# A change to a kernel

A Trainium2 kernel in raw Bass. Each change is traced through the code before it is run; then its result is given, and at the end why.

## The inputs

From the reference program:

~~~python
D_MODEL = 2048
BATCH = 1
SEQ = 256
DEPTH = 1
N_Q_HEADS = 16
N_KV_HEADS = 4
Q_GROUP = N_Q_HEADS // N_KV_HEADS
HEAD_DIM = 128
WINDOW = 128
BLOCK = 128
ATTN_WIDTH = N_Q_HEADS * HEAD_DIM
KV_WIDTH = N_KV_HEADS * HEAD_DIM
SSM_WIDTH = D_MODEL // 2
SSM_GROUP = 16
SSM_GROUPS = SSM_WIDTH // SSM_GROUP
SSM_STATE = 64
DT_MIN = 1e-3
DT_MAX = 1e-1
PEER_HEADS = 8
N_KEYS = 128
N_EXPERTS = N_KEYS * N_KEYS
PEER_QDIM = 256
PEER_HALF = PEER_QDIM // 2
PEER_TOPK = 16
PEER_TOKEN_BLOCK = 128
RMS_EPS = 1e-6
IN_WIDTH = ATTN_WIDTH + 2 * KV_WIDTH + SSM_WIDTH + 2 * D_MODEL
IN_SPLITS = (ATTN_WIDTH, ATTN_WIDTH + KV_WIDTH, ATTN_WIDTH + 2 * KV_WIDTH,
             ATTN_WIDTH + 2 * KV_WIDTH + SSM_WIDTH,
             ATTN_WIDTH + 2 * KV_WIDTH + SSM_WIDTH + D_MODEL)
MIX_WIDTH = D_MODEL
ATTN_WIDTH_2 = MIX_WIDTH // 2
REC_WIDTH = MIX_WIDTH - ATTN_WIDTH_2
N_ATTN_HEADS = 8
V_HEAD_DIM = ATTN_WIDTH_2 // N_ATTN_HEADS
QK_NOPE_DIM = 128
QK_ROPE_DIM = 64
Q_BLOCK = 128
def setup_inputs(seed=0):
    out = dict(first_inputs(seed))
    for name, value in second_inputs(seed + 1).items():
        if name != "x":
            out[name + "_2"] = value
    return out
def setup_inputs(seed=0):
    import zlib
    import numpy as np
    out = dict(_drawn_inputs(seed))
    spreads = {}
    factors = {'mix_norm_g': 3.569,
     'q_norm_g': 6.414,
     'k_norm_g': 6.442,
     'attn_sink': 3.943,
     'ssm_a_re': 64.0,
     'q_norm_g_2': 2.703,
     'k_head_norm_g_2': 2.68,
     'b_rgate_2': 6.192,
     'b_igate_2': 2.901,
     'ffn_norm_g_2': 7.547,
     'ssm_b_re': 2.902,
     'ssm_b_im': 2.893,
     'ssm_c_re': 2.805,
     'ssm_c_im': 2.923,
     'ffn_norm_g': 4.398,
     'conv_b_2': 3.257,
     'attn_out_norm_g_2': 2.903,
     'rec_out_norm_g_2': 2.909}
    for name, (base, spread) in spreads.items():
        noise = np.random.default_rng([zlib.crc32(name.encode()), seed]).standard_normal(out[name].shape)
        drawn = base * np.exp(spread * noise) if base else spread * noise
        out[name] = __import__('jax').numpy.asarray(drawn.astype(out[name].dtype))
    for name, factor in factors.items():
        out[name] = (out[name] * factor).astype(out[name].dtype)
    return out
~~~

## The kernel

This version passes the check below. Parts that the changes do not touch are left out, as marked.

~~~python
from contextlib import ExitStack
import numpy as np
import concourse.bass as bass
from concourse import mybir
F32 = mybir.dt.float32
I32 = mybir.dt.int32
U32 = mybir.dt.uint32
ALU = mybir.AluOpType
ACT = mybir.ActivationFunctionType
AX = mybir.AxisListType.X
ds = bass.ds
P = 128
T = 256
NT = T // P
D = 2048
KD = D // P
# ... lines 17 to 28 left out
NKEY, TOPK, PH = 128, 16, 8
UNITS = NT * PH
TOK_G = P // TOPK
GRP = P // TOK_G
RING = 8
GATHERS = 2 * UNITS * TOPK
DENSE = 32
# ... lines 36 to 51 left out
CHUNKS = 2 * PH
# ... lines 53 to 59 left out
QUERY_ORDER = [(0, 0), (1, 0)] + [(half, hd) for half in range(2) for hd in range(1, PH)]
# ... lines 61 to 69 left out
class Steps:
# ... lines 71 to 75 left out
        return self.n
    def wait(self, upto=None):
        upto = self.n if upto is None else upto
        if upto:
            self.eng.wait_ge(self.sem, upto)
    def link(self, ins):
        self.add(ins)
        self.wait()
    def clear(self):
# ... lines 85 to 94 stand in the diff
    u, g = divmod(n - 2, GRP)
    return 2 * u + g // 8 if u > 0 and g % 8 == 7 and 2 * u + g // 8 < UNITS else None
GATE_T = 8
GATE_N = P // GATE_T
GATE_AT = {101 + 2 * i: i for i in range(GATE_N)} | {136 + 2 * i: GATE_N + i for i in range(GATE_N)}
FIRST_UP = 169
NORM_2 = 269
def gate_batch_at(n):
    return GATE_AT.get(n)
def up_part_at(n):
    return min(max(n - FIRST_UP, 0) * 4 // 3, 4 * DENSE)
def two_blocks(nc, a, out):
    ctx = ExitStack()
    with ctx:
# ... lines 109 to 114 left out
        xs = sb("xs", NT * D)
        hs = sb("hs", NT * D)
# ... lines 117 to 159 left out
        squares_ready = sem("squares_summed")
# ... lines 161 to 221 left out
        stage_ready = sem("indices_ready")
        spread_ready = sem("indices_spread")
        turned = sem("indices_turned")
        stage_t_ready = sem("indices_by_row_ready")
        row_full = [sem(f"row_full{b}") for b in range(RING)]
        dots_done = sem("expert_dots")
        up_used = sem("up_rows_used")
        gelu_ready = sem("gelu_ready")
        wrep_ready = sem("weights_spread")
        v_done = sem("weights_turned")
        stat_ready = sem("weight_blocks_ready")
# ... lines 233 to 238 left out
        du_evac = sem("dense_up_evacuated")
# ... lines 240 to 282 left out
        gain = sc[:, 0:D]
        def cut(base, sizes):
            at, res = base, []
# ... lines 286 to 324 left out
        key_n = big[:, 12288:14336].rearrange("p (h s c) -> p h s c", h=PH, s=2)
        kscore = wring[:, 8192:12288]
        dense_w = wring[:, 0:DENSE * T].rearrange("p (r n) -> p r n", r=DENSE)
        sdn = wring[:, 12288:16384].rearrange("p (b c) -> p b c", b=2)
        sup = wring[:, 12288:16384].rearrange("p (b r c) -> p b r c", b=2, r=4)
        hot_b = wring[:, 8192:8192 + GATE_T * P].rearrange("p (n c) -> p n c", n=GATE_T)
        gate_sb = wring[:, 9472:9984]
        hot_a = wring[:, 9216:9216 + GATE_T * DENSE].rearrange("p (n c) -> p n c", n=GATE_T)
        (rW2, rCA, rCB, rV, rIF, rTP, rPF, rIU, rPU, rP2, rIX, rIM, rGT, rSS, rAC, rGE, rWT, rWR, rDI2, rUI, rGM, rTM,
         rSL, rBL, rDO, rON, rTR, rCH, rRW, rRC, rHT, rKF, rKU, rFL) = cut(0, [256, 256, 256, 32, 32, 32, 32, 32, 16, 32, 16, 16, 32, 8, 32, 32, 16, 128, 256, 256,
                                  256, 768, 768, 1024, 2048, 128, 128, 1, 128, 4, DENSE, DENSE, DENSE, 16])
# ... lines 336 to 338 left out
        d_idx, u_idx, gate_m = usub(rDI2), usub(rUI), sub(rGM)
        tok_sel = sub(rTM).rearrange("p (t a n) -> p t a n", t=NT, a=3)
        selT = sub(rSL).rearrange("p (t a n) -> p t a n", t=NT, a=3)
        keyT = [w.rearrange("p (j c) -> p j c", j=PH) for w in (wring[:, 14336:15360], sub(rBL))]
        pqT = sub(rSL).rearrange("p (k n) -> p k n", k=3)
        w_blocks = sub(rBL).rearrange("p (b g c) -> p b g c", b=2, g=GRP)
# ... lines 345 to 347 left out
        score_of = kscore.rearrange("p (t h s c) -> p t h s c", t=NT, h=PH, s=2)
        first_scores = kscore.rearrange("p (t h s c) -> p t h s c", t=NT, h=PH, s=2)[:, :, :, 0, :]
        squares = wring[:, 12288:14336].rearrange("p (t h c) -> p t h c", t=NT, h=PH)
# ... lines 351 to 407 left out
        def _(sp):
# ... lines 409 to 442 left out
            def query_weights(r_pq, w):
                for i in range(CHUNKS):
# ... lines 445 to 447 left out
                    sp.dma_start(wslot[:, b, :], w[half * PH + hd]).then_inc(wfull[b], 16)
            query_weights(R_PQ, a["peer_w_query"])
            def dense_experts(layer, r_pq, down_t, up_t):
                sp.wait_ge(pop_dve, 5 * layer + 5)
                for r in range(DENSE):
                    b, n = r % 2, layer * DENSE + r
# ... lines 454 to 459 left out
                for m in range(DENSE):
                    b, n = m % 2, layer * DENSE + m
                    if m < 2:
                        sp.wait_ge(sdn_used, (layer + 1) * DENSE)
                    else:
                        sp.wait_ge(sup_used, n - 1)
                    for j in range(4):
                        c, r = divmod(4 * m + j, DENSE)
# ... lines 468 to 470 left out
                sp.wait_ge(sup_used, DENSE * (layer + 1))
# ... lines 472 to 499 left out
        def _(pool):
# ... lines 501 to 506 left out
            st.add(pool.affine_select(out=ident, in_=ident, compare_op=ALU.not_equal, fill=1.0, base=0,
                                      pattern=[[-1, P]], channel_multiplier=1))
            st.link(pool.iota(iota_t, pattern=[[1, T]], base=0, channel_multiplier=0,
# ... lines 510 to 530 left out
            st.link(pool.iota(dist, pattern=[[P, NT], [-1, T]], base=0, channel_multiplier=1,
                              allow_small_or_imprecise_dtypes=True))
            pool.sem_inc(dist_ready, 1)
            pool.wait_ge(dist_ready, 2)
            for sign in (1, -1):
                st.link(pool.affine_select(out=dist, in_=dist, compare_op=ALU.is_ge, fill=HUGE, base=WINDOW,
                                           pattern=[[-sign * P, NT], [sign, T]], channel_multiplier=-sign))
            pool.sem_inc(dist_ready, 1)
            def slot_free(layer, m):
                if m == 6:
                    pool.wait_ge(keys_evac, 4 * (layer + 1))
# ... lines 542 to 555 stand in the diff
                    out=gslot[:, m % RING, :], out_offset=None, in_=table[0],
                    in_offset=bass.IndirectOffsetOnAxis(ap=index, axis=0),
                    bounds_check=NKEY * NKEY - 1, oob_is_err=False).then_inc(row_full[m % RING], 16)
            def popularity_constants(layer):
                pool.wait_ge(h_ready, 2 * (layer + 1))
                st.add(pool.memset(ones_m, 1.0))
                st.add(pool.memset(below, 1.0))
                st.link(pool.iota(chan, pattern=[[0, 1]], base=0, channel_multiplier=1,
                                  allow_small_or_imprecise_dtypes=True))
                st.link(pool.affine_select(out=below, in_=below, compare_op=ALU.is_gt, fill=0.0, base=0,
                                           pattern=[[-1, P]], channel_multiplier=1))
# ... lines 567 to 584 stand in the diff
            for i in range(ROPE // 2):
                st.add(pool.memset(inv_freq[:, i:i + 1], float(
                    np.float32(ROPE_THETA) ** np.float32(-i / np.float32(ROPE // 2)))))
            st.wait()
            pool.sem_inc(consts_ready, 1)
            pool.wait_ge(c_msq, 2)
            st.link(pool.memset(causal, 0.0))
            for lo in (0, 2 * P):
                st.link(pool.affine_select(out=causal[:, lo:lo + P], in_=causal[:, lo:lo + P], compare_op=ALU.is_ge,
                                           fill=-HUGE, base=0, pattern=[[-1, P]], channel_multiplier=1))
# ... lines 595 to 598 left out
        def _(pe):
            def dense_slot(b, r, lhs, used, kt=KD, w_cols=512):
                g, per = b // 4, kt // KS
                if b % per == 0 and used is not None:
# ... lines 603 to 612 left out
            def dense_slot_T(b, r, rhs, used):
                g = b // 4
                if b % 4 == 0 and used is not None:
# ... lines 616 to 637 left out
            def scaled_tile(m, t, kk):
                n = batches[0]
                pe.wait_ge(diag_ready, 2 * m + t + 1)
                if n >= 2:
                    pe.wait_ge(tb_evac, n - 1)
                for j in range(4):
                    c = (kk * 4 + j) * P
                    mm = pe.matmul(tb[n % 2][:, j * P:(j + 1) * P], x[:, t, c:c + P], h[:, t, 0:P], start=True,
                                   stop=True)
                mm.then_inc(tb_filled, 1)
                batches[0] += 1
            def slots_by_tile(bs, r, lhs, used, kt, bank):
                pe.wait_ge(pair_evac[bank // 2], used)
                for t in range(NT):
                    for b in bs:
# ... lines 653 to 660 left out
                        elif t:
# ... lines 662 to 670 left out
            for kk in range(4):
                scaled_tile(0, 0, kk)
            scaled_tile(0, 1, 0)
            scaled_tile(0, 1, 1)
            for b in range(SLOTS):
# ... lines 676 to 678 left out
                if b < 2:
                    scaled_tile(0, 1, b + 2)
# ... lines 681 to 707 left out
            def ssm_tile(k):
                at = (0, 3, 5, 6, 7)
                slots = [divmod(7 * k + i, SLOTS) for i in range(7)]
# ... lines 711 to 827 left out
            def seven_products(n, aT):
                a_, b_, c_, d_ = dense_bank
                for name in RAW_ORDER[n]:
# ... lines 831 to 839 left out
                    elif name == "p2":
# ... lines 841 to 865 left out
            for kk in range(4):
                scaled_tile(1, 0, kk)
            def turn_keys(layer, n):
# ... lines 869 to 872 left out
                for j in range(4):
                    i = n * 4 + j
                    tr = pe.transpose(tb[n % 2][:, j * P:(j + 1) * P], key_n[:, i % PH, i // PH, :], ident)
# ... lines 876 to 886 left out
            def sum_squares(layer, part):
                pe.wait_ge(pop_dve, 5 * layer + part + 1)
                for t in range(NT):
                    for hd in range(4 * part, 4 * part + 4):
                        mm = pe.matmul(tb[0][:, 0:P], ones_m, squares[:, t, hd, :], start=(part == t == hd == 0),
                                       stop=(part == t == 1 and hd == PH - 1))
# ... lines 893 to 897 left out
            def list_product(layer):
                pe.wait_ge(pop_dve, 5 * layer + 4)
                pe.matmul(tb[1][:, P:P + DENSE], ones_m, sub(rHT), start=True, stop=True).then_inc(pop_pe, 1)
            def turn_early(n):
                pe.wait_ge(spread_ready, n + 1)
                pe.matmul(tb[0][:, 256:256 + GRP], sub(rCA)[:, 0:P], tok_div, start=True, stop=True).then_inc(turned, 1)
            def query_chunk(layer, r_pq, b_pq, i):
# ... lines 905 to 907 left out
                for part in range(4):
# ... lines 909 to 915 left out
                    if i == 0 and part < 2:
                        scaled_tile(2 * layer + 1, 1, part + 2)
                    elif i == 0:
# ... lines 919 to 921 left out
                    elif i == 1 and part < 2:
                        turn_keys(layer, part + 2)
                    elif part == (2 if i == 1 else 0):
                        key_scores(layer, b_pq, i - 1)
                    elif (i, part) == (6, 1):
# ... lines 927 to 929 left out
                    elif (i, part) == (9, 2):
                        sum_squares(layer, 1)
                    elif (i, part) == (10, 1):
                        turn_sums(layer)
                    elif (i, part) == (10, 3):
                        list_product(layer)
                    elif i in (12, 14) and part == 2:
                        turn_early(layer * UNITS + i // 2 - 6)
            def peer_scores(layer, r_pq, b_pq):
                scaled_tile(2 * layer + 1, 1, 0)
                scaled_tile(2 * layer + 1, 1, 1)
# ... lines 941 to 944 left out
            def down_quarter(layer, i):
                r, part = divmod(i, 4)
                bank = dense_out[r // 2 % 2]
                if part == 0:
                    pe.wait_ge(sdn_full[r % 2], 16 * (layer * (DENSE // 2) + r // 2 + 1))
                    if r % 2 == 0 and r >= 4:
                        pe.wait_ge(dd_evac, layer * (DENSE // 2) + r // 2 - 1)
                for k in range(4 * part, 4 * part + 4):
                    mm = pe.matmul(bank[:, (r % 2) * T:(r % 2 + 1) * T], sdn[:, r % 2, k * P:(k + 1) * P], hT[:, k, :],
                                   start=(k == 0), stop=(k == KD - 1), skip_group_check=True)
                if part == 3:
                    mm.then_inc(sdn_used, 1)
            def up_part(layer, i):
                c, r = divmod(i, DENSE)
                m = i // 4
                if i == 0:
                    pe.wait_ge(dd_evac, (layer + 1) * (DENSE // 2))
                    pe.wait_ge(gate_evac, (layer + 1) * GRP)
                if r == 0 and c:
                    pe.wait_ge(du_evac, 8 * layer + 2 * c)
                if r % 4 == 0:
                    pe.wait_ge(sup_full[m % 2], 64 * (layer * (DENSE // 2) + m // 2 + 1))
                for t in range(NT):
                    mm = pe.matmul(dense_out[t][:, :], dense_w[:, r, t * P:(t + 1) * P], sup[:, m % 2, r % 4, :],
                                   start=(r == 0), stop=(r == DENSE - 1))
                if r % 4 == 3:
                    mm.then_inc(sup_used, 1)
            def turn_indices(n):
                pe.wait_ge(spread_ready, n + 1)
                pe.matmul(turn_bank[:, 0:GRP], sub(rCA)[:, 0:P], tok_div, start=True, stop=True).then_inc(turned, 1)
            def turn_weights(n):
                pe.wait_ge(wrep_ready, n + 1)
                pe.matmul(turn_bank[:, GRP:2 * GRP], sub(rWR), tok_div, start=True, stop=True).then_inc(v_done, 1)
            def turn_selections(layer, t):
                pe.wait_ge(stage_t_ready, layer * UNITS + (t + 1) * PH)
                if t:
                    pe.wait_ge(gate_evac, layer * GRP + GRP // 2)
                for j in range(3):
                    tr = pe.transpose(gate_bank[:, j * P:(j + 1) * P], tok_sel[:, t, j, :], ident)
                tr.then_inc(sel_done, 1)
            def dense_gates(layer, hb):
                n, bank = layer * NT * GATE_N + hb, dense_out[hb // 2 % 2]
                pe.wait_ge(hot_ready, 2 * n + 2)
                if hb == 0:
                    pe.wait_ge(dd_evac, (layer + 1) * (DENSE // 2))
                if hb % GATE_N == 0:
                    pe.wait_ge(sel_ready, 2 * (layer * NT + hb // GATE_N + 1))
                if hb % 2 == 0 and n >= 4:
                    pe.wait_ge(gate_copied, n // 2 - 1)
                for j in range(GATE_T):
                    q, col = j % 4, (hb % 2 * 2 + j // 4) * P
                    mm = pe.matmul(bank[32 * q:32 * q + 32, col:col + P], hot_a[:, j, :], hot_b[:, j, :], start=True,
                                   stop=True, skip_group_check=True)
                mm.then_inc(hot_mm, 1)
            def turn_gates(layer, b):
                n = layer * GRP + b
                pe.wait_ge(gate_copied, n + 1)
                if n:
                    pe.wait_ge(gate_evac, n)
                for j in range(4):
                    tr = pe.transpose(gate_bank[:, j * P:(j + 1) * P], gate_sb[:, j * P:(j + 1) * P], ident)
                tr.then_inc(gate_done, 1)
            def row_sums(layer, u, g):
                m, j = up_place(u, g), g // 4
                if g == 0:
                    pe.wait_ge(stat_ready, layer * UNITS + u + 1)
                if u == PH and g % 4 == 0:
                    pe.wait_ge(acc_used, 32 * layer + 4 * (j + 1))
                pe.wait_ge(row_full[m % RING], 16 * (layer * (GATHERS // RING) + m // RING + 1))
                for q in range(4):
                    mm = pe.matmul(acc_bank[j][32 * q:32 * q + 32, :], w_blocks[:, u % 2, g, :],
                                   gslot[:, m % RING, q * 512:(q + 1) * 512], start=(u % PH == 0 and g % 4 == 0),
                                   stop=(u % PH == PH - 1 and g % 4 == 3), skip_group_check=True)
                mm.then_inc(up_used, 1)
            def expert_products(layer):
                base = layer * UNITS
# ... lines 1021 to 1050 stand in the diff
                pe.wait_ge(gates_loaded, 32)
                pe.wait_ge(xc_ready, 1)
                for hh in range(NH2):
                    if hh >= 2:
                        pe.wait_ge(gate_act, 2 * (hh - 1))
                    for g in range(2):
                        mm = pe.matmul(mb[hh % 2][:, g * T:(g + 1) * T], w_gates[:, g, hh, :], xcT[:, hh, :],
                                       start=(g == 0), stop=True, skip_group_check=True)
                    mm.then_inc(gate_mm, 1)
# ... lines 1060 to 1074 left out
            for kk in range(4):
                scaled_tile(2, 1, kk)
# ... lines 1077 to 1162 left out
            for c in range(4):
                for s in slots_by_tile(range(2 * c, 2 * c + 2), R_WO2 + 1, hT, 2 * B_WO2 + 4 + (c // 2) * 2, 8,
                                       2 * (c % 2)):
                    if c == 3 and s == 0:
                        for kk in range(4):
                            scaled_tile(3, 0, kk)
# ... lines 1169 to 1171 left out
        def _(act):
            st = Steps(act, acs)
            batches = [0]
            def norm_rms(m):
                for t in range(NT):
# ... lines 1177 to 1179 left out
                    else:
                        act.wait_ge(squares_ready, 2 * m + t + (m == 0))
                    act.activation(stat[:, 4 + t:5 + t], stat[:, t:t + 1], ACT.Sqrt, scale=1.0 / D,
# ... lines 1183 to 1233 left out
            def ssm_tile(k):
                done_after = {0: 1, 1: 3, 2: 3, 3: 5, 4: 5, 5: 7, 6: 7}
                ends = [divmod(7 * k + i, SLOTS) + (done_after[i],) for i in range(7) if (7 * k + i) % 4 == 3]
# ... lines 1237 to 1239 left out
                for s in range(8):
# ... lines 1241 to 1243 left out
                    if k * 8 + s + 1 < 8 * SSM_K:
                        raw_phase(*divmod(k * 8 + s + 1, 8))
# ... lines 1246 to 1262 left out
            def gate_sigmoid(col):
                for t in range(NT):
                    act.activation(proj[:, t, col:col + D], proj[:, t, col:col + D], ACT.Sigmoid).then_inc(gate_sig, 1)
# ... lines 1266 to 1317 left out
            def peer_head(layer, g, keys, r_pq):
# ... lines 1319 to 1326 left out
                for i in range(CHUNKS):
# ... lines 1328 to 1337 left out
                    if i in (3, 13):
                        peer_soft(layer * UNITS + i // 8, i // 8)
            def dense_gelu(layer, p):
                act.wait_ge(sdn_used, layer * DENSE + 2 * p + 2)
                act.activation(dense_w[:, 2 * p:2 * p + 2, :].rearrange("p r n -> p (r n)"), dense_out[p % 2][:, :],
                               ACT.Gelu).then_inc(dd_evac, 1)
            def second_one_hots(layer, hb):
                n = layer * NT * GATE_N + hb
                t, c = hb // GATE_N, hb % GATE_N * GATE_T
                if hb % GATE_N == 0:
# ... lines 1348 to 1350 left out
                i2, gate, minus = ([row[:, c + i:c + i + 1] for i in range(GATE_T)]
                                   for row in (selT[:, t, 1], selT[:, t, 2], tok_sel[:, t, 0]))
                for i in range(GATE_T):
                    ins = act.activation(hot_b[:, i, :], iota_t[:, 0:P], ACT.Abs, scale=-1.0, bias=i2[i])
                st.link(ins)
                for i in range(GATE_T):
                    ins = act.activation(hot_b[:, i, :], hot_b[:, i, :], ACT.Relu, scale=minus[i], bias=gate[i])
                ins.then_inc(hot_ready, 1)
            def copy_gates(layer, b):
                n = layer * GRP + b
# ... lines 1361 to 1364 left out
            def row_gelu(n, b):
                act.wait_ge(dots_done, (n + 1) * TOPK)
                act.activation(sub(rGE)[:, b * TOPK:(b + 1) * TOPK], sub(rAC)[:, b * TOPK:(b + 1) * TOPK],
                               ACT.Gelu).then_inc(gelu_ready, 1)
            def peer_units(layer):
                base = layer * UNITS
                for u in range(UNITS):
                    for k in range(TOPK):
                        n, ahead = u * TOPK + k, 2 * u + k // 8
                        if k % 8 == 4 and u and ahead < UNITS:
                            peer_soft(base + ahead, ahead % 2)
                        for p in range(max(quarter_at(n - 2), 0) // 8, max(quarter_at(n - 1), 0) // 8):
                            dense_gelu(layer, p)
                        if gate_batch_at(n) is not None and gate_batch_at(n) % 2:
                            copy_gates(layer, gate_batch_at(n) // 2)
                        if gate_batch_at(n + 1) is not None:
                            second_one_hots(layer, gate_batch_at(n + 1))
# ... lines 1382 to 1503 left out
        def _(v):
# ... lines 1505 to 1515 left out
            def squares_of(t, lo, hi):
                return v.tensor_tensor_reduce(h[:, t, lo:hi], x[:, t, lo:hi], x[:, t, lo:hi], 1.0, 0.0, ALU.mult, ALU.add,
                                              stat[:, t:t + 1])
# ... lines 1519 to 1522 left out
            def row_scales(m, t):
                v.wait_ge(rms_ready, 2 * m + t + 1)
                st.link(v.reciprocal(stat[:, 6 + t:7 + t], stat[:, 4 + t:5 + t]))
                v.tensor_scalar(h[:, t, 0:P], ident, stat[:, 6 + t:7 + t], None, ALU.mult).then_inc(diag_ready, 1)
            def take_tile(m, t, which=range(4)):
                for kk in which:
                    n, col = batches[0], 16 * m + 4 * kk
                    v.wait_ge(tb_filled, n + 1)
                    v.tensor_tensor(hT[:, kk * 4:(kk + 1) * 4, t * P:(t + 1) * P],
                                    tb[n % 2][:, :].rearrange("p (k n) -> p k n", k=4),
                                    gain_cols[:, col:col + 4].unsqueeze(2).broadcast_to([P, 4, P]),
                                    ALU.mult).then_inc(tb_evac, 1)
                    batches[0] += 1
# ... lines 1536 to 1543 left out
            squares_of(0, 0, D).then_inc(squares_ready, 1)
# ... lines 1545 to 1676 left out
            def attention_head(j, g, r, used):
# ... lines 1678 to 1726 left out
                st.clear()
# ... lines 1728 to 1783 left out
            for n in range(2):
# ... lines 1785 to 1805 left out
                st.clear()
            def output_round(n):
# ... lines 1808 to 1813 left out
                if n == 3:
                    st.link(squares_of(0, 0, 1536))
                    st.link(v.tensor_scalar(stat[:, 8:9], stat[:, 0:1], 1.0 / D, EPS, ALU.mult, ALU.add))
                sums_u_and_v(n)
                st.link(v.tensor_tensor(xc[0][1], xc[0][1], diff_v, ALU.add))
                if n == 3:
                    squares_of(0, 1536, D).then_inc(squares_ready, 1)
                st.add(v.tensor_tensor(xc[1][1], xc[1][1], diff_v, ALU.add))
                st.link(v.tensor_tensor(xc[1][0], xc[1][0], first_u, ALU.add))
                if n == 3:
                    st.link(v.tensor_tensor_reduce(h[:, 0, 1024:D], x[:, 1, 0:1024], x[:, 1, 0:1024], 1.0, 0.0,
                                                   ALU.mult, ALU.add, stat[:, 1:2]))
                    st.link(v.tensor_scalar(stat[:, 9:10], stat[:, 1:2], 1.0 / D, EPS, ALU.mult, ALU.add))
                    row_scales(1, 0)
# ... lines 1828 to 1833 left out
            squares_of(1, 1024, D).then_inc(squares_ready, 1)
            batches[0] += 8
            take_tile(1, 0, (0, 1))
            row_scales(1, 1)
            take_tile(1, 0, (2, 3))
            take_tile(1, 1)
            for t in range(NT):
                normed(0, t)
            def second_pieces_and_norm():
# ... lines 1843 to 1846 left out
                for t in range(NT):
                    second_piece(3, t)
                    squares_of(t, 1536, D).then_inc(squares_ready, 1)
                    row_scales(3, t)
                    take_tile(3, t)
                    normed(1, t)
            def choose_keys(layer, u, s):
                val, iu = sub(rV), usub(rIU)
                src, alt = kscore[:, u * 256 + s * P:u * 256 + (s + 1) * P], sub(rW2)[:, s * P:(s + 1) * P]
                c = 16 * s
                if u < PH:
                    v.wait_ge(sk_evac, CHUNKS * layer + QUERY_ORDER.index((s, u)) + 1)
                st.link(v.max(val[:, c:c + 8], src))
                st.add(v.max_index(iu[:, c:c + 8], val[:, c:c + 8], src))
                st.link(v.match_replace(alt, val[:, c:c + 8], src, -HUGE))
                st.link(v.max(val[:, c + 8:c + 16], alt))
                st.link(v.max_index(iu[:, c + 8:c + 16], val[:, c + 8:c + 16], alt))
# ... lines 1864 to 1870 left out
            def rank_keys(layer):
# ... lines 1872 to 1881 left out
                v.tensor_scalar(sub(rHT), iota_t[:, 0:DENSE], rank, chan, ALU.is_equal, ALU.mult).then_inc(pop_dve, 1)
            def list_keys(layer):
                v.wait_ge(pop_pe, 3 * layer + 3)
                st.add(v.tensor_copy(dense_keys, tb[1][:, P:P + DENSE]))
                st.link(v.tensor_copy(dense_u, tb[1][:, P:P + DENSE]))
                v.sem_inc(pop_dve, 1)
            def choose_pairs(u):
                val, cand = sub(rV), sub(rCA)
                b = u % 2
                c3 = cand.rearrange("p (a b) -> p a b", a=TOPK)
                st.link(v.tensor_tensor(c3, val[:, 0:16].unsqueeze(2).broadcast_to([P, 16, 16]),
                                        val[:, 16:32].unsqueeze(1).broadcast_to([P, 16, 16]), ALU.add))
                top = sub(rTP)[:, b * TOPK:(b + 1) * TOPK]
                pos = usub(rPU)
                st.link(v.max(top[:, 0:8], cand))
                st.add(v.max_index(pos[:, 0:8], top[:, 0:8], cand))
                st.link(v.match_replace(sub(rCB), top[:, 0:8], cand, -HUGE))
                st.link(v.max(top[:, 8:16], sub(rCB)))
                v.tensor_scalar(sub(rSS)[:, b:b + 1], top[:, 0:1], -1.0, None, ALU.mult).then_inc(topk_v, 1)
                st.link(v.max_index(pos[:, 8:16], top[:, 8:16], sub(rCB)))
            def decode_rows(unit, u):
                b, t, hd = u % 2, u // PH, u % PH
# ... lines 1904 to 1920 left out
                if u == 0:
                    v.tensor_copy(d_idx[:, mine], sub(rIX)).then_inc(stage_ready, 1)
            def decode_gates(unit, u):
                b, t, hd = u % 2, u // PH, u % PH
# ... lines 1925 to 1927 left out
                st.link(v.tensor_tensor(match, tok_sel[:, t, 0, cols].unsqueeze(2).broadcast_to([P, TOPK, DENSE]),
                                        dense_keys.unsqueeze(1).broadcast_to([P, TOPK, DENSE]), ALU.is_equal))
                st.link(v.tensor_reduce(sub(rFL), match, AX, ALU.max))
                st.link(v.scalar_tensor_tensor(sub(rIM), sub(rFL), float(SKIP), sub(rIX), ALU.mult, ALU.add))
                if u:
                    v.tensor_copy(d_idx[:, mine], sub(rIM)).then_inc(stage_ready, 1)
# ... lines 1934 to 1944 left out
            def decode(unit, u):
                decode_rows(unit, u)
                decode_gates(unit, u)
            def collect(unit, u):
                v.wait_ge(turned, unit + 1)
                rows = tb[0][:, 256:256 + GRP] if u < 2 else turn_bank[:, 0:GRP]
                v.tensor_copy(u_idx[:, u * GRP:(u + 1) * GRP], rows).then_inc(stage_t_ready, 1)
            def row_dot(layer, u, k):
                m, n = down_place(u, k), (layer * UNITS + u) * TOPK + k
                if n:
                    v.wait_ge(dots_done, n)
                v.wait_ge(row_full[m % RING], 16 * (layer * (GATHERS // RING) + m // RING + 1))
                i = u % 2 * TOPK + k
                v.tensor_tensor_reduce(dot_out, gslot[:, m % RING, :], h[:, u // PH, :], 1.0, 0.0, ALU.mult, ALU.add,
                                       sub(rAC)[:, i:i + 1]).then_inc(dots_done, 1)
            def spread_weights(n, u):
                b = u % 2
                v.wait_ge(gelu_ready, n + 1)
                st.link(v.tensor_tensor(sub(rWT), gate_m[:, u * TOPK:(u + 1) * TOPK],
                                        sub(rGE)[:, b * TOPK:(b + 1) * TOPK], ALU.mult))
                v.tensor_tensor(sub(rWR).rearrange("p (i k) -> p i k", i=TOK_G),
                                sub(rWT).unsqueeze(1).broadcast_to([P, TOK_G, TOPK]),
                                tok_mod.unsqueeze(2).broadcast_to([P, TOK_G, TOPK]),
                                ALU.mult).then_inc(wrep_ready, 1)
            def weight_blocks(n, u):
                if n >= 2:
                    v.wait_ge(up_used, (n - 1) * GRP)
                v.wait_ge(v_done, n + 1)
                v.tensor_tensor(
                    w_blocks[:, u % 2].rearrange("p (q r) c -> p q r c", q=4),
                    turn_bank[:, GRP:2 * GRP].rearrange("p (q r) -> p q r", q=4).unsqueeze(3)
                    .broadcast_to([P, 4, 4, 32]),
                    col_mask.unsqueeze(1).broadcast_to([P, 4, 4, 32]), ALU.mult).then_inc(stat_ready, 1)
            def add_row_sums(layer, t, j):
                rows = slice(32 * j, 32 * j + 32)
                v.wait_ge(up_used, (layer * UNITS + t * PH + PH - 1) * GRP + 4 * j + 4)
                for q in range(4):
                    xc = x[rows, t, q * 512:(q + 1) * 512]
                    v.tensor_tensor(xc, acc_bank[j][32 * q:32 * q + 32, :], xc, ALU.add).then_inc(acc_used, 1)
                v.wait_ge(acc_used, 4 * (layer * 8 + t * 4 + j + 1))
                v.sem_inc(x_rows, 4)
            def add_dense(layer, c):
                v.wait_ge(sup_used, layer * DENSE + (c + 1) * (DENSE // 4))
                for t in range(NT):
                    xc = x[:, t, c * 512:(c + 1) * 512]
                    v.tensor_tensor(xc, dense_out[t][:, :], xc, ALU.add).then_inc(du_evac, 1)
                v.wait_ge(du_evac, 8 * layer + 2 * c + 2)
                v.sem_inc(x_dense, 2)
            def take_selections(layer, t):
                v.wait_ge(sel_done, layer * NT + t + 1)
                v.tensor_scalar(tok_sel[:, t, 0, :], gate_bank[:, 2 * P:3 * P], -1.0, None, ALU.mult).then_inc(sel_ready, 1)
                v.tensor_copy(selT[:, t].rearrange("p a n -> p (a n)"), gate_bank[:, 0:3 * P]).then_inc(sel_ready, 1)
            def first_one_hots(layer, hb):
                n = layer * NT * GATE_N + hb
                t, c = hb // GATE_N, hb % GATE_N * GATE_T
                if hb % GATE_N == 0:
                    v.wait_ge(sel_ready, 2 * (layer * NT + t + 1))
                if n:
                    v.wait_ge(hot_mm, n)
                v.tensor_tensor(hot_a, selT[:, t, 0, c:c + GATE_T].unsqueeze(2).broadcast_to([P, GATE_T, DENSE]),
                                dense_keys.unsqueeze(1).broadcast_to([P, GATE_T, DENSE]),
                                ALU.is_equal).then_inc(hot_ready, 1)
            def take_gates(layer, b):
                v.wait_ge(gate_done, layer * GRP + b + 1)
                if b == 0:
                    v.wait_ge(dd_evac, (layer + 1) * (DENSE // 2))
                w = dense_w[:, :, b * 16:(b + 1) * 16]
                v.tensor_tensor(w, gate_bank[:, 0:16 * DENSE].rearrange("p (n r) -> p r n", r=DENSE), w,
                                ALU.mult).then_inc(gate_evac, 1)
            def peer_units(layer):
                base = layer * UNITS
# ... lines 2016 to 2018 left out
                for s in range(2):
                    choose_keys(layer, 0, s)
                choose_pairs(0)
                decode_rows(base, 0)
                square_scores(layer, 0)
                for k in range(EARLY_DOTS):
                    row_dot(layer, 0, k)
                square_scores(layer, 1)
                rank_keys(layer)
                row_dot(layer, 0, EARLY_DOTS)
                list_keys(layer)
                decode_gates(base, 0)
                for s in range(2):
                    choose_keys(layer, 1, s)
                collect(base, 0)
                choose_pairs(1)
# ... lines 2035 to 2082 stand in the diff
            v.sem_inc(x_ready, 16)
            squares_of(1, 0, D).then_inc(squares_ready, 1)
            row_scales(2, 1)
            take_tile(2, 1)
            v.wait_ge(rope_loaded, 16 * 5)
            v.wait_ge(consts_ready, 2)
            st.link(v.tensor_copy(pos_f, pos_i))
            a0, a1, n0 = ang[:, 0], ang[:, 1], rnd[:, 0]
            for t in range(NT):
# ... lines 2092 to 2248 left out
            st.clear()
            with v.Fori(0, NH2 // 2) as i2:
# ... lines 2251 to 2270 left out
                st.clear()
# ... lines 2272 to 2281 left out
def kernel(**inputs):
# ... lines 2283 to 2286 left out
    for tail, down, up in (("", "peer_down", "peer_up"), ("_2", "peer_u_2", "peer_v_2")):
        d, u = given[down][0], given[up][0]
        given["dense_down" + tail] = np.ascontiguousarray(
            d.reshape(NKEY, NKEY, KD, P).transpose(0, 3, 2, 1)).reshape(NKEY, P, D)
        given["dense_up" + tail] = np.ascontiguousarray(u.reshape(NKEY, NKEY, 4, 512).transpose(2, 0, 1, 3))
    for name in ("peer_w_query", "peer_w_q_2"):
        given[name] = np.ascontiguousarray(
            given[name][0].reshape(KD, P, PH, 2, P).transpose(3, 2, 1, 0, 4)).reshape(CHUNKS, P, D)
# ... lines 2295 to 2298 left out
    y = nc.dram_tensor("out0", (1, T, D), F32, kind="ExternalOutput").ap()
# ... lines 2300 to 2303 left out
~~~

## The check

Each version is built for the chip and then run in the instruction-level simulator with its race detector on. The run must end, and the outputs must be finite and agree with the reference within bounds. A version can fail by a data race, a semaphore race, a deadlock, NaN or inf, wrong values, a read of memory that it has not written, or a refusal by the build. The simulator fills memory that was never written with NaN and refuses most reads of bytes that still belong to an earlier tile. The race detector takes semaphore waits and drains, with what follows from them, as order. Queue order serves between TensorE's matmuls and transposes, except in the row-tile case below; on another engine it does not order a compute instruction's write after an earlier compute instruction's read, whatever the distance. It also counts as data races, when nothing orders them, two engines on one PSUM bank and 32-partition quadrant, reads included; two matmuls from different row tiles of one tiling mode into one bank and quadrant; and two Pool instructions in which different Q7 cores both read or both write the same 16 partitions, the cores being counted from each operand's start partition. A wait on an engine's compute instruction covers its earlier compute instructions. Most reads of SBUF or PSUM bytes last written under another tensor's name are refused, padding included.

## Change 1, to the kernel above

~~~diff
--- before.py
+++ after.py
@@ -85,10 +85,15 @@
         self.wait()
         self.eng.sem_clear(self.sem)
         self.n = 0
+LAG = 3
+FIRST_DOWN = TOPK + LAG
+STEPS = UNITS * TOPK + FIRST_DOWN
 def down_place(u, k):
-    return TOPK + (u - 1) * 2 * TOPK + 2 * k + 1 if u else k
+    i = u * TOPK + k
+    return i if i < FIRST_DOWN else 2 * i + 1 - FIRST_DOWN
 def up_place(u, g):
-    return TOPK + u * 2 * TOPK + 2 * g if u < UNITS - 1 else GATHERS - TOPK + g
+    i = u * GRP + g
+    return min(FIRST_DOWN + 2 * i, GATHERS // 2 + i)
 def quarter_at(n):
     return min(4 + max(n - TOPK, 0) * 3 // 2, 4 * DENSE)
 def turned_at(n):
@@ -542,14 +547,14 @@
                 m -= RING
                 if m < 0:
                     return
-                if m < TOPK:
+                if m < FIRST_DOWN:
                     pool.wait_ge(dots_done, layer * UNITS * TOPK + m + 1)
-                elif m >= GATHERS - TOPK:
-                    pool.wait_ge(up_used, layer * UNITS * GRP + m - (GATHERS - TOPK) + (UNITS - 1) * GRP + 1)
-                elif (m - TOPK) % 2 == 0:
-                    pool.wait_ge(up_used, layer * UNITS * GRP + (m - TOPK) // 2 + 1)
+                elif m >= GATHERS - FIRST_DOWN:
+                    pool.wait_ge(up_used, layer * UNITS * GRP + m - GATHERS // 2 + 1)
+                elif (m - FIRST_DOWN) % 2 == 0:
+                    pool.wait_ge(up_used, layer * UNITS * GRP + (m - FIRST_DOWN) // 2 + 1)
                 else:
-                    pool.wait_ge(dots_done, layer * UNITS * TOPK + TOPK + (m - TOPK) // 2 + 1)
+                    pool.wait_ge(dots_done, layer * UNITS * TOPK + FIRST_DOWN + (m - FIRST_DOWN) // 2 + 1)
             def fetch(layer, m, table, index):
                 slot_free(layer, m)
                 pool.indirect_dma_start(
@@ -567,18 +572,18 @@
                 pool.sem_inc(pop_const, 1)
             def gathers(layer, down, up):
                 base = layer * UNITS
-                for u in range(UNITS + 1):
-                    for k in range(TOPK):
-                        if u:
-                            if k == 0:
-                                pool.wait_ge(stage_t_ready, base + u)
-                            i = (u - 1) * GRP + k
-                            fetch(layer, up_place(u - 1, k), up, u_idx[:, i:i + 1])
-                        if u < UNITS:
-                            if k == 0:
-                                pool.wait_ge(stage_ready, base + u + 1)
-                            i = u * TOPK + k
-                            fetch(layer, down_place(u, k), down, d_idx[:, i:i + 1])
+                for n in range(STEPS):
+                    i = n - FIRST_DOWN
+                    if i >= 0:
+                        u, g = divmod(i, GRP)
+                        if g == 0:
+                            pool.wait_ge(stage_t_ready, base + u + 1)
+                        fetch(layer, up_place(u, g), up, u_idx[:, i:i + 1])
+                    u, k = divmod(n, TOPK)
+                    if u < UNITS:
+                        if k == 0:
+                            pool.wait_ge(stage_ready, base + u + 1)
+                        fetch(layer, down_place(u, k), down, d_idx[:, n:n + 1])
             popularity_constants(0)
             gathers(0, a["peer_down"], a["peer_up"])
             pool.wait_ge(x_ready, 16)
@@ -1021,30 +1026,29 @@
                 pe.wait_ge(stage_t_ready, base + 2)
                 for i in range(quarter_at(0)):
                     down_quarter(layer, i)
-                for u in range(UNITS + 1):
-                    for g in range(GRP):
-                        n = u * GRP + g
-                        if u and g == 0:
-                            turn_weights(base + u - 1)
-                        if gate_batch_at(n - 1) is not None and gate_batch_at(n - 1) % 2:
-                            turn_gates(layer, gate_batch_at(n - 1) // 2)
-                        if gate_batch_at(n) is not None:
-                            dense_gates(layer, gate_batch_at(n))
-                        if turned_at(n) is not None:
-                            turn_indices(base + turned_at(n))
-                        if n in (84, 134):
-                            turn_selections(layer, int(n == 134))
-                        if u:
-                            row_sums(layer, u - 1, g)
-                        for i in range(quarter_at(n), quarter_at(n + 1)):
-                            down_quarter(layer, i)
-                        for i in range(up_part_at(n), up_part_at(n + 1)):
-                            up_part(layer, i)
-                        if layer == 0 and n in (NORM_2, NORM_2 + 1):
-                            if n == NORM_2:
-                                pe.wait_ge(du_evac, 8)
-                            scaled_tile(2, 0, 2 * (n - NORM_2))
-                            scaled_tile(2, 0, 2 * (n - NORM_2) + 1)
+                for n in range(STEPS):
+                    u, g = divmod(n - FIRST_DOWN, GRP)
+                    if g == GRP - 2 and 0 <= u + 1 < UNITS:
+                        turn_weights(base + u + 1)
+                    if gate_batch_at(n - 1) is not None and gate_batch_at(n - 1) % 2:
+                        turn_gates(layer, gate_batch_at(n - 1) // 2)
+                    if gate_batch_at(n) is not None:
+                        dense_gates(layer, gate_batch_at(n))
+                    if turned_at(n) is not None:
+                        turn_indices(base + turned_at(n))
+                    if n in (84, 134):
+                        turn_selections(layer, int(n == 134))
+                    if u >= 0:
+                        row_sums(layer, u, g)
+                    for i in range(quarter_at(n), quarter_at(n + 1)):
+                        down_quarter(layer, i)
+                    for i in range(up_part_at(n), up_part_at(n + 1)):
+                        up_part(layer, i)
+                    if layer == 0 and n in (NORM_2, NORM_2 + 1):
+                        if n == NORM_2:
+                            pe.wait_ge(du_evac, 8)
+                        scaled_tile(2, 0, 2 * (n - NORM_2))
+                        scaled_tile(2, 0, 2 * (n - NORM_2) + 1)
             peer_scores(0, R_PQ, B_PQ)
             expert_products(0)
             def lru_gates():
@@ -2035,48 +2039,48 @@
                 decode(base + 1, 1)
                 for k in range(EARLY_DOTS + 1, TOPK):
                     row_dot(layer, 0, k)
-                for u in range(UNITS + 1):
-                    for k in range(TOPK):
-                        n = u * TOPK + k
-                        if 0 < u < UNITS:
-                            row_dot(layer, u, k)
-                        if u and k == 0:
-                            weight_blocks(base + u - 1, u - 1)
-                        ahead, part = 2 * u + k // 8, k % 8
-                        if n == 4:
-                            collect(base + 1, 1)
-                        if part == 4 and 3 <= ahead <= UNITS:
-                            collect(base + ahead - 1, ahead - 1)
-                        if u and ahead < UNITS:
-                            if part in (0, 2):
-                                choose_keys(layer, ahead, part // 2)
-                            elif part == 4:
-                                choose_pairs(ahead)
-                            elif part == 6:
-                                decode(base + ahead, ahead)
-                        if n in (85, 135):
-                            take_selections(layer, int(n == 135))
-                        hb = gate_batch_at(n - 2)
-                        if hb is not None and hb % (16 // GATE_T) == 16 // GATE_T - 1:
-                            take_gates(layer, hb // (16 // GATE_T))
-                        if gate_batch_at(n + 1) is not None:
-                            first_one_hots(layer, gate_batch_at(n + 1))
-                        if u in (PH, UNITS) and k % 4 == 0 and k:
-                            add_row_sums(layer, u // PH - 1, k // 4 - 1)
-                        if u == PH + 1 and k == 0:
-                            add_row_sums(layer, 0, 3)
-                        for c in range(4):
-                            if up_part_at(n - 1) < DENSE * (c + 1) <= up_part_at(n):
-                                add_dense(layer, c)
-                        if layer == 0 and n == NORM_2 - 1:
-                            squares_of(0, 0, D).then_inc(squares_ready, 1)
-                            row_scales(2, 0)
-                        elif layer == 0 and n == NORM_2 + 1:
-                            take_tile(2, 0)
-                    if u < UNITS:
-                        spread_weights(base + u, u)
-                    st.clear()
+                for n in range(STEPS):
+                    u, k = divmod(n, TOPK)
+                    if 0 < u < UNITS:
+                        row_dot(layer, u, k)
+                    if 0 < u <= UNITS and k == 0:
+                        spread_weights(base + u - 1, u - 1)
+                    if 0 < u <= UNITS and k == LAG - 1:
+                        weight_blocks(base + u - 1, u - 1)
+                    ahead, part = 2 * u + k // 8, k % 8
+                    if n == 4:
+                        collect(base + 1, 1)
+                    if part == 4 and 3 <= ahead <= UNITS:
+                        collect(base + ahead - 1, ahead - 1)
+                    if u and ahead < UNITS:
+                        if part in (0, 2):
+                            choose_keys(layer, ahead, part // 2)
+                        elif part == 4:
+                            choose_pairs(ahead)
+                        elif part == 6:
+                            decode(base + ahead, ahead)
+                    if n in (85, 135):
+                        take_selections(layer, int(n == 135))
+                    hb = gate_batch_at(n - 2)
+                    if hb is not None and hb % (16 // GATE_T) == 16 // GATE_T - 1:
+                        take_gates(layer, hb // (16 // GATE_T))
+                    if gate_batch_at(n + 1) is not None:
+                        first_one_hots(layer, gate_batch_at(n + 1))
+                    t, late = divmod(n - FIRST_DOWN - (PH - 1) * TOPK, PH * TOPK)
+                    if t >= 0 and late in (4, 8, 12, 16):
+                        add_row_sums(layer, t, late // 4 - 1)
+                    for c in range(4):
+                        if up_part_at(n - 1) < DENSE * (c + 1) <= up_part_at(n):
+                            add_dense(layer, c)
+                    if layer == 0 and n == NORM_2 - 1:
+                        squares_of(0, 0, D).then_inc(squares_ready, 1)
+                        row_scales(2, 0)
+                    elif layer == 0 and n == NORM_2 + 1:
+                        take_tile(2, 0)
+                    if k == TOPK - 1:
+                        st.clear()
                 add_row_sums(layer, 1, 3)
+                st.clear()
                 v.wait_ge(x_rows, 32 * (layer + 1))
                 v.wait_ge(x_dense, 8 * (layer + 1))
             peer_units(0)
~~~

### Trace

1. Hunks in order.
- Constants: LAG = 3, FIRST_DOWN = 19, STEPS = 275. `down_place` and `up_place` give new ring places.
- `slot_free`: new thresholds on `dots_done` and `up_used` for reusing `gslot`.
- `gathers`: one flat loop; up fetch i = n-19, then down fetch n; waits on `stage_t_ready` and `stage_ready`.
- `expert_products` (PE): flat loop; `turn_weights` moves to g == 14 of the preceding unit; `row_sums` starts at n = 19. Touches `turn_bank`, `acc_bank`, `v_done`, `up_used`.
- `peer_units` (DVE): `spread_weights` at k == 0, `weight_blocks` at k == 2, `add_row_sums` retimed, `st.clear` at k == 15 and after the loop.

2. Places. UNITS = 16, GRP = 16, GATHERS = 512. Down i = 0..18 take 0..18, i = 19 takes 2*19+1-19 = 20, i = 255 takes 492. Up i = 0 takes 19, i = 236 takes min(491, 492) = 491, i = 237 takes 493, i = 238 takes 494, i = 255 takes 511. Every place 0..511 is used once. Issue order: n = 19 gives 19 then 20; n = 255 gives 491 then 492; n = 256 gives 493. It matches.

3. Slot reuse. Previous place 18 waits dots 19. 19 is up i = 0, waits `up_used` 1. 20 waits dots 19+0+1 = 20, the count for i = 19. 492 waits 19+236+1 = 256. 493 waits 493-256+1 = 238, for i = 237. 503, the last, waits 248. Each value names the reader of that slot, so neither `gslot` nor `row_full` is reused early.

4. Can the ring deadlock? DVE step i needs place 2i-18, hence up place 2i-19 issued, whose slot was last held by up i-23, consumed at PE step i-4. PE step 17 needs `wrep_ready` from DVE step 16; PE step 19 needs `stat_ready` from DVE step 18. In general PE step i-4 asks for DVE steps no later than i-5 from these waits. First trip: DVE step 16 reads place 16, PE step 17 turns, DVE step 18 makes blocks, PE step 19 sums. Unit 2's `weight_blocks` at DVE step 50 waits `up_used` 16, from PE step 34. The cycle does not close.

5. Accumulator banks. `add_row_sums(0, 0)` is at n = 19+112+4 = 135 and waits for `row_sums(7, 3)` at PE step 134. `row_sums(8, 0)` at n = 147 waits `acc_used` 4, produced at DVE step 135. j = 3 comes at DVE step 147 and is needed at PE step 159. For t = 1 late = 16 would be n = 275, outside the loop, and the line after the loop covers it. That holds.

6. `sub(rWR)` reuse: `spread_weights(u)` writes it after `weight_blocks(u-1)` waited `v_done`, so the PE read has finished. `w_blocks` reuse: `v.wait_ge(up_used, (n - 1) * GRP)` covers the unit two back. Both closed.

7. `turn_bank`. It holds two things: `turn_bank[:, 0:GRP]` from `turn_indices` and `turn_bank[:, GRP:2 * GRP]` from `turn_weights`. DVE reads the first in `collect` and the second in `weight_blocks`. These 32 fp32 columns lie within one PSUM bank, on all quadrants. Per the Trainium skill's PSUM page, a TensorE write and a VectorE read in one bank and quadrant collide even at disjoint columns, so every PE write needs an order against every DVE read.

8. Does `turn_weights(u)` come after earlier reads? It waits `wrep_ready` u+1, incremented at DVE step 16u+16, later in DVE order than `weight_blocks(u-1)` (16u+2) and `collect` of unit 2u (16u+12). A wait on that instruction covers the earlier ones. Closed.

9. Does `turn_indices` come after `weight_blocks`? `turned_at(n)` is unchanged: n = 16u+9 gives 2u, n = 16u+17 gives 2u+1, for u >= 1. So n = 25 gives unit 2, n = 33 gives unit 3. New `turn_weights`: g == 14 with n-19 = 16(u-1)+14, so n = 16u+17; u = 0 at 17, u = 1 at 33. Both now fall on step 33.

10. PE step 33 by hand. `turn_weights(1)`: waits `wrep_ready` 2, matmul into columns 16:32, `v_done` becomes 2. No gate batch (the first is at 101). `turn_indices(3)`: `pe.wait_ge(spread_ready, 4)`, then a matmul into columns 0:16. `row_sums(0, 14)` comes only afterwards, and has no `stat_ready` wait since g is 14.
DVE step 34 (u = 2, k = 2): `weight_blocks(1)` waits `v_done` 2 and reads columns 16:32.

11. Could `spread_ready` 4 imply that read is over? Its increment is in left-out lines. The data is the index set of unit 3, decoded at DVE step 30 (ahead = 3, part 6). It must be signalled before `collect(3)` at DVE step 36, since `collect` waits `turned`. The printed DVE lines at steps 31 to 36 before `collect` contain no call that spreads indices, which leaves `decode` at step 30 or another engine fed by it. No printed line makes that signal follow step 34.

12. The opposite order: does `weight_blocks(1)` wait for `turn_indices(3)`? Its waits are `v_done` 2, incremented before that matmul, and `up_used` for n >= 2 only, none here. `row_dot` 32 to 34 waits gathers, whose slots depend on PE steps up to about 30. `turned` 4 is waited on only at step 36. So neither order exists.

13. What used to hold it: `turn_weights(1)` sat at step 32 of the old loop and `row_sums(1, 0)` waited `stat_ready` 2 in the same step, one step before `turn_indices(3)`. That wait followed the DVE read. Now `row_sums(1, 0)` is at step 35, two steps late. The same pairing recurs at 49, 65 and on to 129. For the even units, n = 16u+9 lies after `row_sums(u-1, 0)` at 16u+3, so those stay ordered.

14. `st.clear` waits its own count before clearing, and the extra clear after the loop handles the three-step tail. Nothing there.

15. Weighing. Places, slot waits, accumulators and ring progress hold. The fault is the PE write by `turn_indices(2u+1)` against the DVE read by `weight_blocks(u)`, in one PSUM bank, with no wait in either direction, first met at step 33 of layer 0. The detector needs only the missing order, though the hidden `spread_ready` line leaves a little doubt. A data race is forecast.

Verdict before the run: it fails with a data race (chance of passing: 7 in 100).

### Result

The version failed with a data race.

~~~text
PsumBankConflict: PSUM bank conflict (core 0): DVE READ(bank6) and the earlier PE WRITE(bank6) both use PSUM bank 6, partitions 0-31, and nothing orders them: the earlier instruction is PE instruction #2049 and engine DVE is only synchronized with PE instructions through #2048.
Prior Instruction I-12270 :  PE Matmult wait:S[indices_spread]>=4 out=[dt.float32@bank6_set:[[512, 128], [1, 16]]] in=[dt.float32@cn_set+760:[[976, 128], [1, 16]], dt.float32@sc_set+256:[[7168, 128], [1, 128]]] start_tensor_calc=True stop_tensor_calc=True tile_size=(128, 128) tile_position=(0, 0)  update:S[indices_turned]++1
Current Instruction I-23050 : DVE TensorTensor wait:S[weights_turned]>=2 out=[dt.float32@sc_set+4072:[[7168, 128], [1, 512]]] in=[dt.float32@bank6_set+16:[[512, 128], [1, 16], [0, 32]], dt.float32@cn_set+776:[[976, 128], [0, 4], [1, 128]]] op=AluOpType.mult  update:S[weight_blocks_ready]++1
~~~

## Trying a fix

Step 10 found it and step 13 named the lost guard. PE #2049, waiting `indices_spread` 4, is `turn_indices(3)` into bank6 columns 0:16; the DVE read after `weights_turned` 2 is `weight_blocks(1)` on bank6+16. PE needs `stat_ready` at the odd turns.

~~~diff
--- before.py
+++ after.py
@@ -1036,4 +1036,5 @@
                         dense_gates(layer, gate_batch_at(n))
                     if turned_at(n) is not None:
+                        pe.wait_ge(stat_ready, base + (turned_at(n) + 1) // 2)
                         turn_indices(base + turned_at(n))
                     if n in (84, 134):
~~~

Turn 2u+1 waits for count u+1, covering `weight_blocks(u)`; turn 2u waits for u, already met. The new risk is a cycle: PE step 16u+17 now waits for DVE step 16u+18. That DVE step's ring slots need PE step 16u+14, and its gate waits precede the turn in PE order, so none closes. A second fault hidden behind the first, perhaps in left-out lines, is the main doubt. Chance of passing: 84 in 100.

The patched version passed the check.

The pass confirms that the `stat_ready` wait orders the pair and that no cycle closes in the simulator; the patched version was not run on a chip. The patch cures the fault. It gives up the overlap of `turn_indices(2u+1)` with `weight_blocks(u)`, and PE also holds its later work at that step until the read is over. At the even turns `row_sums(u-1, 0)` has already met the wait, so nothing is added there.

## Why change 1 failed

The deciding rule is in the message and on the Trainium skill's PSUM page: two engines on one bank and quadrant must be ordered, reads included, and different columns do not help. A wait on `v_done` covers the weights matmul and what PE issued before it, not the indices matmul behind it.

In the original kernel `row_sums(1, 0)` waited `stat_ready` 2 at step 32, so the read was over before step 33.

On a chip nothing separates the failing pair, and the page reports `PSUM_COLLISION` and mostly wrong data for colliding readers; harm is possible whenever they overlap (not run).

The trace in hindsight. The forecast was right. Steps 9, 10 and 12 decided it, and they hold. Step 11 leaned on the left-out increment of `spread_ready`; the result settles that it gives no order against this read. The patched version uses the same places, slot waits and accumulator timing, so its pass supports steps 2 to 6 in the simulator.

To carry over. When a retiming moves a matmul or a wait, list for each PSUM bank and quadrant the matmuls that write it and the reads by other engines, whatever their columns. For each read and each matmul there, check that waits or drains, with what follows from them, order one after the other: for instance, the read waits for that matmul or a later PE matmul or transpose, or the matmul comes after a wait that covers the read.
